# A change to a kernel

A Trainium2 kernel in raw Bass. Each change is traced through the code before it is run; then its result is given, and at the end why.

## The inputs

From the reference program:

~~~python
D_MODEL = 1024
BATCH = 1
SEQ = 1024
DEPTH = 1
DEC_BATCH = 8
DEC_SEQ = 8
PAST_LEN = 1024
PAGE_SIZE = 128
N_HEADS = 8
HEAD_DIM = 64
V_DIM = 2 * HEAD_DIM
QK_WIDTH = N_HEADS * 2 * HEAD_DIM
ATTN_WIDTH = N_HEADS * V_DIM
POOL_WINDOWS = (2, 4, 8, 16)
N_POOL_GROUPS = len(POOL_WINDOWS)
POOL_WIDTH = 1024
POOL_GROUP = POOL_WIDTH // N_POOL_GROUPS
POOL_BUF = max(POOL_WINDOWS) - 1
D_FF = 2816
CONV_W = 3
FFN_BUF = CONV_W - 1
Q_BLOCK = 128
EPS = 1e-6
NEG = -1e30
IN_WIDTH = 2 * QK_WIDTH + ATTN_WIDTH + POOL_WIDTH + 2 * D_MODEL
SPLITS = (QK_WIDTH, 2 * QK_WIDTH, 2 * QK_WIDTH + ATTN_WIDTH,
          2 * QK_WIDTH + ATTN_WIDTH + POOL_WIDTH,
          2 * QK_WIDTH + ATTN_WIDTH + POOL_WIDTH + D_MODEL)
kernel_name = "diffattn_pool_gated_hybrid_step"
~~~

The reference program's inputs, by name, type and shape:

~~~text
x_prompt: float32 [1, 1024, 1024]
x_sample: float32 [8, 8, 1024]
cache_k: float32 [1, 80, 128, 8, 128]
cache_v: float32 [1, 80, 128, 8, 128]
state_pool: float32 [1, 8, 15, 1024]
state_ffn_conv: float32 [1, 8, 2, 5632]
page_table: int32 [8, 8]
norm_mix: float32 [1, 1024]
w_in: float32 [1, 1024, 6144]
q_norm: float32 [1, 2, 64]
k_norm: float32 [1, 2, 64]
lambda_q1: float32 [1, 64]
lambda_k1: float32 [1, 64]
lambda_q2: float32 [1, 64]
lambda_k2: float32 [1, 64]
head_norm: float32 [1, 8, 128]
w_pool: float32 [1, 4, 256, 256]
pool_scale: float32 [1, 4, 256]
w_attn_branch: float32 [1, 1024, 1024]
w_pool_branch: float32 [1, 1024, 1024]
w_out: float32 [1, 1024, 1024]
norm_ffn: float32 [1, 1024]
w_up: float32 [1, 1024, 5632]
conv_w: float32 [1, 3, 5632]
conv_b: float32 [1, 5632]
w_down: float32 [1, 2816, 1024]
~~~

## The kernel

This version passes the check below. Parts that the changes do not touch are left out, as marked.

~~~python
from contextlib import ExitStack
import concourse.bass as bass
from concourse import mybir
F32 = mybir.dt.float32
F32R = mybir.dt.float32r
I32 = mybir.dt.int32
ALU = mybir.AluOpType
ACT = mybir.ActivationFunctionType
AX = mybir.AxisListType
P = 128
EPS = 1e-6
NEG = -1e30
# ... lines 13 to 19 left out
):
    D = x_prompt.shape[2]
    KT = D // P
    SEQ = x_prompt.shape[1]
    NB, NS = x_sample.shape[0], x_sample.shape[1]
    NSAMP = NB * NS
    TOK = SEQ + NSAMP
    QT = SEQ // P
    TT = QT + 1
# ... lines 29 to 35 left out
    NG, GW = w_pool.shape[1], w_pool.shape[2]
# ... lines 37 to 41 left out
    CW = 3 * P
    CHUNKS = [(0, CW), (CW, CW), (2 * CW, TOK - 2 * CW)]
# ... lines 44 to 51 left out
    def at(name, shape, dt, offset):
        n = 4
        for s in shape[1:]:
            n *= s
        assert offset >= base and offset + n <= X_END, (name, offset + n - X_END)
        return nc.alloc_sbuf_tensor_at(name, shape, dt, offset=offset)
# ... lines 58 to 97 left out
    gain_fm = const("gain_fm", [P, 16])
    act_hi = at("act_hi", [P, KT, TOK], F32R, R1)
    act_lo = at("act_lo", [P, KT, TOK], F32R, R1 + R1_BYTES // 2)
# ... lines 101 to 124 left out
    with ctx:
        PS = ctx.enter_context(nc.psum_tensor("PS", [P, 8, 512], F32))
        scores_ps = PS[:, 0:4, :].rearrange("p (c b) n -> p c (b n)", c=2)
        PJ, B_PT, B_O = 4, 6, 7
        def sem(name):
            return ctx.enter_context(nc.semaphore(name))
# ... lines 131 to 203 left out
        def pe_project(e, n, slot, s, between, first=False):
# ... lines 205 to 222 left out
        def pe_qk_transposes(e, n, slot, g, use, parts=(0, 1)):
# ... lines 224 to 323 left out
        def act_split_w(e, m, slot, piece):
# ... lines 325 to 329 left out
            e.activation(w_hi[slot][:, a:b, :, :], w_raw[:, a:b, :, :], ACT.Copy).then_inc(w_head, 1)
        def act_evac_projection(e, n, slot, s, stored):
# ... lines 332 to 334 left out
            e.activation(raw[slot][0:rows(s), s, :], PS[0:rows(s), PJ + (slot + s) % 2, 0:3 * VD],
                         ACT.Copy).then_inc(pj_free, 1)
        def act_evac_qk(e, n, slot, g, use, parts=(0, 1)):
            for part in parts:
# ... lines 339 to 341 left out
                if g < 2:
                    e.activation(dst[slot][:, 3 * g * P:3 * g * P + w], PS[:, B_O, 0:w],
                                 ACT.Copy).then_inc(b7_free, 1)
                else:
                    e.activation(dst_s[:, bass.ds(n, 1), :], PS[:, B_O, 2 * P:w].unsqueeze(1), ACT.Copy)
                    e.activation(dst[slot][:, 3 * g * P:3 * g * P + w], PS[:, B_O, 0:w],
                                 ACT.Copy).then_inc(b7_free, 1)
        def act_evac_probs(e, h, s, g):
# ... lines 350 to 352 left out
            e.activation(PTs[(PT_AT[s] + g) % 2][:, 0:w], PS[:, B_PT, 0:w], ACT.Copy).then_inc(pt_free, 1)
# ... lines 354 to 361 left out
        def act_head(e, h, slot, proj, split, stored):
            for s in range(TT):
# ... lines 364 to 393 left out
                if s >= 1:
# ... lines 395 to 398 left out
                    e.activation(osb[:, s - 1, :], PS[:, B_O, 0:VD], ACT.Copy).then_inc(b7_free, 1)
# ... lines 400 to 406 left out
        def act_phase1(e):
# ... lines 408 to 413 left out
            for t in range(TT):
                for half in range(2):
                    e.wait_ge(tr_x, 2 * t + half + 1)
                    e.activation(act_hi[:, 4 * half:4 * half + 4, t * P:t * P + rows(t)],
                                 PS[:, 2 * (t % 2) + half, :].rearrange("p (a b) -> p a b", b=P)[:, :, 0:rows(t)],
                                 ACT.Copy).then_inc(hi_x, 1)
# ... lines 420 to 437 left out
        def dve_normalize_x(e, t):
            e.wait_ge(rstd_x, t + 1)
            e.scalar_tensor_tensor(out=xt[t % 3][0:rows(t), :], in0=xt[t % 3][0:rows(t), :],
                                   scalar=rst[0:rows(t), t % 4, 0:1], in1=gain_x[0:rows(t), :],
                                   op0=ALU.mult, op1=ALU.mult).then_inc(xn_x, 1)
        def dve_tail_x(e, t):
            for half in range(2):
                e.wait_ge(hi_x, 2 * t + half + 1)
                src = PS[:, 2 * (t % 2) + half, :].rearrange("p (a b) -> p a b", b=P)[:, :, 0:rows(t)]
                e.tensor_tensor(act_lo[:, 4 * half:4 * half + 4, t * P:t * P + rows(t)], src,
                                act_hi[:, 4 * half:4 * half + 4, t * P:t * P + rows(t)].bitcast(F32),
                                ALU.subtract).then_inc(lo_x, 1)
# ... lines 450 to 455 left out
        def dve_scale_qk(e, n, slot, g):
            e.wait_ge(rstd_qk, n * 3 + g + 1)
            src = raw[slot][:, 3 * g:3 * g + 3, 0:2 * VD].rearrange("p t (c d) -> p t c d", d=HD)
            e.tensor_tensor(src, src, rs[:, 0:12].rearrange("p (t c) -> p t c", t=3).unsqueeze(3)
                            .to_broadcast([P, 3, 4, HD]), ALU.mult).then_inc(scaled_qk, 1)
        def dve_max(e, step, h, s):
# ... lines 462 to 466 left out
            e.tensor_scalar(negm[:, s % 2, :], row_max[:, s % 2, :], -SCALE, None, ALU.mult).then_inc(negm_ready, 1)
        def dve_probs(e, step, h, s):
# ... lines 469 to 474 left out
            e.scalar_tensor_tensor(out=E[b][:, 0, 0:n], in0=E[b][:, 1, 0:n], scalar=rden[:, b, 1:2],
                                   in1=E[b][:, 0, 0:n], op0=ALU.mult, op1=ALU.add).then_inc(p_ready, 1)
# ... lines 477 to 538 left out
        def pool_gain_qk(e, n, slot, g):
            e.wait_ge(scaled_qk, n * 3 + g + 1)
            part = raw[slot][:, 3 * g:3 * g + 3, 0:2 * VD]
            e.tensor_tensor(part, part, gain_qk[:, :].unsqueeze(1).to_broadcast([P, 3, 2 * VD]),
                            ALU.mult).then_inc(gained_qk, 1)
        def pool_split_w(e, m, slot, piece):
            a, b = SPLITS[piece]
            e.wait_ge(w_head, m * 3 + piece + 1)
            e.tensor_tensor(w_lo[slot][:, a:b, :, :], w_raw[:, a:b, :, :],
                            w_hi[slot][:, a:b, :, :].bitcast(F32), ALU.subtract).then_inc(w_tail, 1)
# ... lines 549 to 621 left out
        def sp_load_w(e, m):
            for x in range(3):
                e.dma_start(w_raw[:, :, x, :], w_in_v[:, :, bass.ds(m * VD + x * D, VD)]).then_inc(w_ld, 16)
        def sp_store_kv(e, h, slot):
            e.wait_ge(gained_qk, h * 3 + 3)
            for dst_p, dst_s, x in ((k_prompt, k_sample, 1), (v_prompt, v_sample, 2)):
                e.dma_start(dst_p[0, 0][:, bass.ds(h, 1), :].rearrange("(t p) a d -> p t (a d)", p=P),
                            raw[slot][:, 0:QT, x * VD:(x + 1) * VD]).then_inc(kv_st[slot], 16)
                e.dma_start(dst_s[0][:, :, bass.ds(h, 1), :].rearrange("b q a d -> (b q) (a d)"),
                            raw[slot][0:NSAMP, QT, x * VD:(x + 1) * VD]).then_inc(kv_st[slot], 16)
# ... lines 632 to 636 left out
        def sp_phase1(e):
# ... lines 638 to 661 left out
            fm_load(e, 0, gate_cols(0), lambda: e.wait_ge(w_tail, 3 * NH))
# ... lines 663 to 669 left out
        R2U = R3 + fit(KT, TOK)
        R2 = R2U + fit(KT, TOK)
# ... lines 672 to 717 left out
        N_FILL = N_FP + KT
        N_U, N_GP, N_PL, N_PB, N_AB, N_UP = N_FILL, N_FILL + KT, 3 * KT, 4 * KT, 5 * KT, 6 * KT
# ... lines 720 to 728 left out
        def pe_chunk(e, p, between):
            n, c = divmod(p, NC)
            use = NH * TT + p
            if c == 0:
                e.wait_ge(fw_tail, n + 1)
            e.wait_ge(pj_free, use + 1)
            c0, cw = CHUNKS[c]
# ... lines 736 to 742 left out
        def act_chunk(e, p):
            n, c = divmod(p, NC)
            use = NH * TT + p
            c0, cw = CHUNKS[c]
# ... lines 747 to 752 left out
            e.activation(dst, PS[:, PJ + use % 2, 0:cw], ACT.Copy).then_inc(pj_free, 1)
            if c == NC - 1 and n + 2 <= N_U:
                fm_head(e, n + 2, n % 2)
# ... lines 756 to 759 left out
        def pool_chunk(e, p):
            n, c = divmod(p, NC)
            if c == NC - 1 and n + 2 <= N_U:
                fm_tail(e, n + 2, n % 2)
                e.wait_ge(fw_tail, n + 3)
        def sp_chunk(e, p):
            n, c = divmod(p, NC)
            if c == 0 and n >= 1 and n + 2 <= N_U:
                fm_load(e, n + 2, gate_cols(n + 2) if n + 2 < N_U else w_in_cols(COL_U))
# ... lines 769 to 773 left out
        def pe_key_page(e, b, j):
            g = b * NPG + j
            e.wait_ge(k_ld[g % RK], 16 * (g // RK + 1))
            for odd in range(2):
                idx = 2 * j + odd
                e.wait_ge(kt_copied, b * KT_PER + idx - 1 if idx else b * KT_PER)
# ... lines 780 to 785 left out
        def pe_page_scores(e, b, j):
# ... lines 787 to 789 left out
            for odd in range(2):
                idx = 2 * j + odd
                e.wait_ge(kt_copied, b * KT_PER + idx + 1)
                for q in range(HG):
                    ins = e.matmul(PS[4 * NS * q:4 * NS * (q + 1), B_S + j // HALF_PG, j % HALF_PG * PAGE:(j % HALF_PG + 1) * PAGE],
                                   queries(b, 2 * q + odd), ktp[idx % 4][:, q * PAGE:(q + 1) * PAGE],
                                   start=odd == 0, stop=odd == 1)
                ins.then_inc(sc_half, 1)
        def pe_new_scores(e, b):
            for odd in range(2):
                for q in range(HG):
                    h = 2 * q + odd
                    ins = e.matmul(PS[4 * NS * q:4 * NS * (q + 1), B_NEW, 0:NSAMP], queries(b, h), kT_s[:, h, :],
# ... lines 803 to 855 left out
        def act_store(e, b, par, h):
            e.dma_start(o_dram[bass.ds(SEQ + b * NS, NS), h * VD:(h + 1) * VD],
                        os_sb[par][h // 2 * 4 * NS + h % 2 * NS:, h % 2 * VD:(h % 2 + 1) * VD][0:NS, :]).then_inc(os_st[par], 16)
        def act_key_page(e, b, j):
            for odd in range(2):
                idx = 2 * j + odd
                e.wait_ge(kt_full, b * KT_PER + idx + 1)
                if b * KT_PER + idx >= 4:
                    e.wait_ge(sc_half, b * KT_PER + idx - 3)
                e.activation(ktp[idx % 4][:, :], PS[:, B_KT + odd, :], ACT.Copy).then_inc(kt_copied, 1)
        def act_sample_exp(e, b):
            par = b % 2
            e.wait_ge(snm_ready, b + 1)
            e.activation(es[par][:, 0:PASTK], PS[:, B_S:B_S + 2, :].rearrange("p a b -> p (a b)"), ACT.Exp,
                         bias=snm[:, par, :], scale=SCALE, accum_out=sden[:, par, 0:1])
            e.activation(es[par][:, PASTK:PASTK + NSAMP], s_new[:, par, :], ACT.Exp,
                         bias=snm[:, par, :], scale=SCALE, accum_out=sden[:, par, 1:2]).then_inc(es_done, 1)
        def act_take_values(e, b):
            e.wait_ge(os_st[b % 2], b // 2 * (16 * NH) + 1)
            e.wait_ge(os_full, b + 2)
            e.activation(os_sb[b % 2][:, :], PS[:, B_OS, 0:2 * VD], ACT.Copy).then_inc(os_copied, 1)
# ... lines 877 to 897 left out
        def dve_keys(e, step, b):
            par = b % 2
            e.wait_ge(sc_new, b + 1)
            e.tensor_tensor(s_new[:, par, :], PS[:, B_NEW, 0:NSAMP], window[:, NSAMP - NS - b * NS:2 * NSAMP - NS - b * NS],
# ... lines 902 to 909 left out
            e.tensor_scalar(snm[:, par, :], smax[:, par, 2:3], -SCALE, None, ALU.mult).then_inc(snm_ready, 1)
# ... lines 911 to 913 left out
            step(e.tensor_tensor(sden[:, par, 3:4], sden[:, par, 3:4], coef[:, :], ALU.mult))
            e.tensor_scalar(pick_r[par][:, :], pick[:, 0:NH * NS], sden[:, par, 3:4], None, ALU.mult).then_inc(pick_done, 1)
# ... lines 916 to 921 left out
        def dve_phase2(e, step):
            e.wait_ge(kt_full, 1)
            step(e.memset(window[:, :], NEG))
            step(e.tensor_copy(window[:, NSAMP - NS:NSAMP], new_mask[:, :]))
            for i in range(2):
                step(e.memset(es[i][:, PASTK + NSAMP:PASTK + PAGE], 0.0))
            step(e.memset(v_new[NSAMP:P, :], 0.0))
# ... lines 929 to 960 left out
        def sp_load_page(e, g, ring, sems, cache):
            page = e.value_load(pgt[0:1, g:g + 1], min_val=0, max_val=NPHYS - 1)
            e.dma_start(ring[g % len(ring)][:, :], cache[0, bass.ds(page, 1)].rearrange("a p h d -> (a p) (h d)")
# ... lines 964 to 972 left out
        def sp_load_new_values(e):
            e.dma_start(v_new[0:NSAMP, :], v_sample[0].rearrange("b q h d -> (b q) (h d)")).then_inc(vn_ld, 16)
        def after_first(j):
            return not (isinstance(j, int) and j == 0)
# ... lines 977 to 999 left out
                if step in CHUNK_AT:
                    sp_chunk(e, CHUNK_AT[step])
        r = Region(STREAM, RING)
        fw_raw = r("fw_raw", [P, KT, P])
        fw_hi, fw_lo, fw_at = [], [], []
        for i in range(2):
            fw_at.append(r.at)
# ... lines 1007 to 1013 stand in the diff
        sig_p = at("sig_p", [P, KT, TOK], F32, R3)
        UE = BUF + SEQ + NB * (BUF + NS)
        r = Region(R2U, R2)
        u_ext = [r(f"u_ext{i}", [P, UE]) for i in range(2)]
        u_sum = [r(f"u_sum{i}", [P, UE]) for i in range(2)]
        u_col = [r(f"u_col{i}", [P, NSAMP + BUF]) for i in range(2)]
        sp_rows = r("sp_rows", [NB * BUF, D])
        u_rows = r("u_rows", [NSAMP + BUF, D])
        gain_rows = at("gain_rows", [2 * KT, P], F32, RING + 2 * fit(D))
        r = Region(RING + fit(D), RING + 2 * fit(D))
        conv_rows = [r(f"conv_rows{i}", [4 * FT, P]) for i in range(2)]
        ffn_rows = r("ffn_rows", [P, 6, P])
# ... lines 1026 to 1031 stand in the diff
        st_col = [r(f"st_col{i}", [P, 4, 2 + 2 * NB]) for i in range(2)]
        fw_ld = sem("fw_ld")
        fw_head = sem("fw_head")
        fw_tail = sem("fw_tail")
        fm_full = sem("fm_full")
        fm_free = sem("fm_free")
        prep_ld = sem("prep_ld")
        sp_ld = sem("sp_ld")
# ... lines 1040 to 1043 left out
        pre_copied = sem("pre_copied")
        u_ready = sem("u_ready")
        d_done = sem("d_done")
        ucol_ready = sem("ucol_ready")
        ur_full = sem("ur_full")
        ur_copied = sem("ur_copied")
        ur_st = sem("ur_st")
        gp_done = sem("gp_done")
# ... lines 1052 to 1058 stand in the diff
        scaled_o = sem("scaled_o")
        o_tr = sem("o_tr")
        ot_done = sem("ot_done")
        o_head = sem("o_head")
        o_tail = sem("o_tail")
        sa_ld = [sem(f"sa_ld{i}") for i in range(2)]
        sa_done = sem("sa_done")
        m_sum = sem("m_sum")
# ... lines 1067 to 1072 left out
        def fm_done(e, n):
            e.wait_ge(fm_full, n + 3)
        def fm_parts(slot):
            b = 3 * slot
            return ((PS[:, b:b + 2, 0:CW], 0, 2 * CW), (PS[:, b + 2:b + 3, 0:TOK - 2 * CW], 2 * CW, TOK))
        def cols(tile, lo, hi):
            v = tile[:, lo:hi]
# ... lines 1080 to 1117 stand in the diff
                for kt in range(KT):
                    for w, x, first, last in ((fw_hi, hi, True, False), (fw_hi, lo, False, False), (fw_lo, hi, False, True)):
                        ins = e.matmul(PS[:, 3 * slot + c, 0:cw], w[slot][:, kt, :], x[:, kt, c0:c0 + cw],
                                       start=first and kt == 0, stop=last and kt == KT - 1)
            ins.then_inc(fm_full, 1)
        def pairs(e, n0, body):
            with e.Fori(0, KT // 2) as i:
                for slot in range(2):
                    body(n0 + i * 2 + slot, i * 2 + slot, slot)
        def o_index(idx):
            return QT if idx == 0 else idx - 1
        def pe_o_transposes(e, idx, n_rows):
            e.wait_ge(scaled_o, idx + 1)
            for half in range(2):
                e.wait_ge(ot_done, idx * 2)
                for j in range(4):
                    h = 4 * half + j
                    ins = e.transpose(PS[:, 6 + half, j * P:j * P + n_rows], o_tile[0:n_rows, h * P:(h + 1) * P],
                                      ident[0:n_rows, 0:n_rows])
                ins.then_inc(o_tr, 1)
        def pe_phase3(e):
# ... lines 1139 to 1150 left out
            def u_rows_transpose(m):
# ... lines 1152 to 1154 left out
                e.transpose(PS[0:NSAMP + BUF, 7, 0:P], u_col[m % 2][:, :], ident[:, :]).then_inc(ur_full, 1)
# ... lines 1156 to 1160 left out
            for m in range(KT):
                pe_fm_tile(e, N_U + m, m % 2, act_hi, act_lo)
# ... lines 1163 to 1166 left out
                else:
                    u_rows_transpose(m - 1)
                if m + 1 < KT:
                    prefix_transpose(m + 1)
            pe_fm_tile(e, N_GP, 0, act_hi, act_lo)
            u_rows_transpose(KT - 1)
            pe_fm_tile(e, N_GP + 1, 1, act_hi, act_lo)
# ... lines 1174 to 1189 stand in the diff
        def act_phase3(e):
            phase2_over(e)
            e.wait_ge(prep_full, 1)
            for m in range(KT):
                n = N_U + m
                fm_head(e, n + 1, 1 - m % 2)
                if m == 0:
# ... lines 1197 to 1202 left out
                samples = ext[:, BUF + SEQ:UE].rearrange("p (b x) -> p b x", b=NB)
                e.wait_ge(pre_full, m + 1)
                e.activation(samples[:, :, 0:BUF], PS[:, 6, 0:NB * BUF].rearrange("p (b x) -> p b x", b=NB),
                             ACT.Copy).then_inc(pre_copied, 1)
                fm_done(e, n)
                b = 3 * (m % 2)
                e.activation(ext[:, BUF:BUF + 2 * CW].rearrange("p (a b) -> p a b", a=2), PS[:, b:b + 2, 0:CW], ACT.Copy)
                e.activation(ext[:, BUF + 2 * CW:BUF + SEQ], PS[:, b + 2, 0:SEQ - 2 * CW], ACT.Copy).then_inc(u_ready, 1)
                e.activation(samples[:, :, BUF:BUF + NS],
                             PS[:, b + 2, SEQ - 2 * CW:TOK - 2 * CW].rearrange("p (b x) -> p b x", b=NB),
                             ACT.Copy).then_inc(fm_free, 1)
                if m:
                    act_u_rows(e, m - 1)
                if m < N_FP:
                    e.activation(sig_p[:, m, :], sig_p[:, m, :], ACT.Sigmoid)
            def gate(n, m, slot):
                fm_done(e, n)
                for ps, lo, hi in fm_parts(slot):
                    ins = e.activation(cols(sig_p[:, m, :], lo, hi), ps, ACT.Sigmoid)
                ins.then_inc(fm_free, 1)
# ... lines 1223 to 1257 stand in the diff
                e.wait_ge(m_sum, m + 1)
                e.activation(flat(m_hi, m), sa_ring[slot][:, :], ACT.Copy).then_inc(m_head, 1)
            def act_sig_a(pair, slot):
                e.wait_ge(sa_ld[slot], pair * 16 + 16)
                e.activation(sa_ring[slot][:, :], sa_ring[slot][:, :], ACT.Sigmoid).then_inc(sa_done, 1)
            act_sig_a(0, 0)
            with e.Fori(0, KT // 2 - 1) as i:
                for slot in range(2):
                    merged_head(N_AB + i * 2 + slot, i * 2 + slot, slot, i)
            merged_head(N_UP - 2, KT - 2, 0, KT // 2 - 1)
            fm_head(e, N_UP, 0)
            fm_done(e, N_UP - 1)
# ... lines 1270 to 1272 left out
            e.activation(m_hi[:, KT - 1, :], sa_ring[1][:, :], ACT.Copy).then_inc(m_head, 1)
        def act_u_rows(e, m):
            e.wait_ge(ur_full, m + 1)
            e.activation(u_rows[:, m * P:(m + 1) * P], PS[0:NSAMP + BUF, 7, 0:P], ACT.Copy).then_inc(ur_copied, 1)
        def dve_pool_tile(e, step, m):
            e.wait_ge(u_ready, m + 1)
            e.wait_ge(fm_free, N_U + m + 3)
# ... lines 1280 to 1287 left out
            e.scalar_tensor_tensor(out=dT[:, m, 0:SEQ], in0=s[:, BUF:BUF + SEQ], scalar=1.0 / win,
                                   in1=ext[:, BUF:BUF + SEQ], op0=ALU.mult, op1=ALU.subtract)
            v = s[:, BUF + SEQ:UE].rearrange("p (b x) -> p b x", b=NB)
            x = ext[:, BUF + SEQ:UE].rearrange("p (b x) -> p b x", b=NB)
            step(e.scalar_tensor_tensor(out=dT[:, m, SEQ:TOK].rearrange("p (b x) -> p b x", b=NB),
                                        in0=v[:, :, BUF:BUF + NS], scalar=1.0 / win, in1=x[:, :, BUF:BUF + NS],
                                        op0=ALU.mult, op1=ALU.subtract))
            w = win - 1
            step(e.tensor_tensor(dT[:, m, 0:w], s[:, BUF:BUF + w], inv_cnt[:, 0:w], ALU.mult))
# ... lines 1297 to 1302 stand in the diff
                            ALU.add).then_inc(sumsq_o, 1)
            e.wait_ge(rstd_o, idx + 1)
            v = o.rearrange("p (h d) -> p h d", h=NH)
            e.tensor_tensor(v, v, rst[0:n_rows, 0, 0:NH].unsqueeze(2).to_broadcast([n_rows, NH, VD]), ALU.mult).then_inc(scaled_o, 1)
        def dve_take_o(e, idx, n_rows, c0):
            e.wait_ge(o_tr, idx * 2 + 2)
# ... lines 1309 to 1315 stand in the diff
            e.tensor_copy(gain_fm[:, KT:2 * KT], PS[:, 7, KT:2 * KT])
            e.tensor_copy(conv_c[:, :, :].rearrange("p a b -> p (a b)"), PS[:, 7, 2 * KT:PREP7])
            pre = ffn_pre[:, :, :, :].rearrange("p a b c -> p (a b c)")
            e.tensor_copy(pre[:, 0:4 * P], PS[:, 6, :])
            e.tensor_copy(pre[:, 4 * P:4 * P + 3 * P // 2], PS[:, 7, PREP7:PREP7 + 3 * P // 2]).then_inc(prep_done, 1)
            for i in range(2):
                e.wait_ge(ga_st[i], 16 * KT // 2)
# ... lines 1323 to 1340 stand in the diff
                step.n = n0 + i * 2
                for slot in range(2):
                    m = i * 2 + slot
                    dve_normalize_o(e, step, m + 1)
                    fm_done(e, N_PB + m)
                    for ps, lo, hi in fm_parts(slot):
                        v = cols(flat(sig_p, m), lo, hi)
                        ins = e.tensor_tensor(v, ps, v, ALU.mult)
# ... lines 1349 to 1359 stand in the diff
                e.wait_ge(sa_done, m + 1)
                for ps, lo, hi in fm_parts(slot):
                    v = cols(sa, lo, hi)
                    ins = e.tensor_tensor(v, ps, v, ALU.mult)
                ins.then_inc(fm_free, 1)
                between(0)
                e.wait_ge(fm_free, N_AB + m + 3)
# ... lines 1367 to 1369 left out
                e.tensor_tensor(flat(m_lo, m), sa[:, :], flat(m_hi, m).bitcast(F32),
                                ALU.subtract).then_inc(m_tail, 1)
# ... lines 1372 to 1376 left out
        def dve_d_tail(e, kt):
            e.wait_ge(d_head, kt + 1)
            e.tensor_tensor(act_lo[:, kt, :], dT[:, kt, :], act_hi[:, kt, :].bitcast(F32),
                            ALU.subtract).then_inc(d_tail, 1)
        def pool_phase3(e, step):
# ... lines 1382 to 1387 left out
            for m in range(KT):
                fm_tail(e, N_U + m + 1, 1 - m % 2)
                e.wait_ge(u_ready, m + 1)
                e.wait_ge(fm_free, N_U + m + 3)
                if m >= 2:
                    e.wait_ge(ur_full, m - 1)
                x = u_ext[m % 2]
                e.tensor_copy(u_col[m % 2][:, 0:NSAMP].rearrange("p (b q) -> p b q", b=NB),
                              x[:, BUF + SEQ:UE].rearrange("p (b x) -> p b x", b=NB)[:, :, BUF:BUF + NS]
                              ).then_inc(ucol_ready, 1)
# ... lines 1398 to 1405 stand in the diff
                step.n = n0 + i * 4
                for slot in range(2):
                    m = i * 2 + slot
                    pool_rstd_o(e, step, m + 1)
                    fm_tail(e, N_PB + m + 1, 1 - slot)
            step.n = n0 + 2 * KT
            pairs(e, N_AB, lambda n, m, slot: fm_tail(e, n + 1, 1 - slot))
        def pool_rstd_o(e, step, idx):
            e.wait_ge(sumsq_o, idx + 1)
# ... lines 1415 to 1417 left out
        UR_STORES = 1 + NB + 1
        def w_in_cols(c):
            return w_in_v[:, :, bass.ds(c, P)]
        def matrix_cols(w):
            v = w[0].rearrange("(kt p) n -> p kt n", p=P)
            return lambda c: v[:, :, bass.ds(c, P)]
# ... lines 1424 to 1441 left out
        def sp_phase3(e):
            phase2_over(e)
            e.dma_start(sp_rows[:, :], state_pool[0].rearrange("b r n -> (b r) n")).then_inc(sp_ld, 16)
            e.dma_start(o_tile[0:NSAMP, :], o_dram[SEQ:TOK, :]).then_inc(o_ld, 16)
            e.dma_start(pool_sample[0, :, 0:BUF - NS, :], state_pool[0, :, NS:BUF, :]).then_inc(ur_st, 16)
            for m in range(1, KT):
                fm_load(e, N_U + m, w_in_cols(COL_U + m * P))
            for i in range(2):
                fm_load(e, N_GP + i, w_in_cols(COL_GP + (N_FP + i) * P))
            e.wait_ge(ur_copied, KT)
# ... lines 1452 to 1459 stand in the diff
                e.dma_start(o_tile[:, :], o_dram[bass.ds(i * P, P), :]).then_inc(o_ld, 16)
                fm_load(e, N_PB + 1 + i, matrix_cols(w_pool_branch)(P + i * P))
            e.wait_ge(o_tr, 2 * TT - 2)
            e.dma_start(o_tile[:, :], o_dram[SEQ - P:SEQ, :]).then_inc(o_ld, 16)
            fm_load(e, N_AB, matrix_cols(w_attn_branch)(0))
            for i in range(2):
                e.wait_ge(ga_st[i], 16 * KT // 2)
            e.wait_ge(o_tr, 2 * TT)
            for m in range(2):
                e.dma_start(sa_ring[m][:, :], ga_dram[:, m, :]).then_inc(sa_ld[m], 16)
            fm_load(e, N_AB + 1, matrix_cols(w_attn_branch)(P))
            def load_behind_merge(i, slot):
                e.wait_ge(m_sum, i + 1)
                e.dma_start(wo_raw[:, bass.ds(i, 1), :], w_out[0, bass.ds(i * P, P), :].unsqueeze(1)).then_inc(wo_ld, 16)
                e.wait_ge(m_tail, i + 1)
                e.dma_start(sa_ring[slot][:, :].unsqueeze(1), ga_dram[:, bass.ds(i + 2, 1), :]).then_inc(sa_ld[slot], 16)
            with e.Fori(0, KT // 2 - 1) as k:
                for slot in range(2):
                    fm_load(e, N_AB + 2 + k * 2 + slot, matrix_cols(w_attn_branch)(2 * P + (k * 2 + slot) * P))
                    load_behind_merge(k * 2 + slot, slot)
            fm_load(e, N_UP, matrix_cols(w_up)(0))
# ... lines 1481 to 1484 left out
        wo_raw = at("wo_raw", [P, KT, D], F32, R3)
        x1 = at("x1", [P, TT, D], F32, R2U - fit(TT, D))
        wo_hi = at("wo_hi", [P, KT, D], F32R, R1)
        wo_lo = at("wo_lo", [P, KT, D], F32R, R1 + fit(KT, D))
        gain_h = at("gain_h", [P, D], F32, R1 + 2 * fit(KT, D))
        xn = at("xn", [P, D], F32, RING)
# ... lines 1491 to 1504 left out
        def pe_phase4(e):
            for t in range(TT):
                if t < 2:
                    e.wait_ge(fm_free, N_UP + 1 + t)
                if t >= 2:
                    e.wait_ge(x1_done, t - 1)
                for kt in range(KT):
# ... lines 1512 to 1516 left out
                    for a, w, first, last in ((m_h, wo_hi, True, False), (m_h, wo_lo, False, False), (m_l, wo_hi, False, True)):
                        for half in range(2):
                            ins = e.matmul(PS[0:rows(t), 2 * (t % 2) + half, :], a, w[:, kt, half * 512:(half + 1) * 512],
                                           start=first and kt == 0, stop=last and kt == KT - 1)
# ... lines 1521 to 1533 left out
        def h_half(t, half):
            ps = PS[:, 6 + half, :].rearrange("p (a b) -> p a b", b=P)[:, :, 0:rows(t)]
            s = (slice(None), slice(4 * half, 4 * half + 4), slice(t * P, t * P + rows(t)))
            return ps, m_hi[s], m_lo[s]
        def act_wo_head(e, kt):
# ... lines 1539 to 1541 left out
            e.activation(wo_hi[:, kt, :], wo_raw[:, kt, :], ACT.Copy).then_inc(wo_head, 1)
        def dve_wo_tail(e, kt):
            e.wait_ge(wo_head, kt + 1)
            e.tensor_tensor(wo_lo[:, kt, :], wo_raw[:, kt, :], wo_hi[:, kt, :].bitcast(F32),
                            ALU.subtract).then_inc(wo_tail, 1)
        def act_phase4(e):
            for kt in range(2, KT):
                act_wo_head(e, kt)
            for t in range(TT + 1):
# ... lines 1551 to 1556 left out
                if t:
                    for half in range(2):
                        e.wait_ge(tr_h, 2 * (t - 1) + half + 1)
                        ps, hi, _ = h_half(t - 1, half)
                        e.activation(hi, ps, ACT.Copy).then_inc(hi_h, 1)
        def dve_phase4(e, step):
# ... lines 1563 to 1566 left out
            for t in range(TT):
                e.wait_ge(wo_full, t + 1)
                if t == QT:
                    e.memset(x1[NSAMP:P, t, :], 0.0)
# ... lines 1571 to 1575 left out
                e.scalar_tensor_tensor(out=xn[0:rows(t), :], in0=x1[0:rows(t), t, :], scalar=rst[0:rows(t), t % 4, 0:1],
                                       in1=gain_h[0:rows(t), :], op0=ALU.mult, op1=ALU.mult).then_inc(xn_h, 1)
            dve_h_tail(e, TT - 1)
        def dve_h_tail(e, t):
            for half in range(2):
                e.wait_ge(hi_h, 2 * t + half + 1)
                ps, hi, lo = h_half(t, half)
                e.tensor_tensor(lo, ps, hi.bitcast(F32), ALU.subtract).then_inc(lo_h, 1)
# ... lines 1584 to 1596 left out
        FE = 2 + SEQ + NB * (2 + NS)
        FC = FE - 2
        r = Region(R1, X0)
        f_hi = [r(f"f_hi{i}", [P, TOK + NSAMP], F32R) for i in range(4)]
        f_lo = [r(f"f_lo{i}", [P, SEQ], F32R) for i in range(4)]
# ... lines 1602 to 1605 left out
        r = Region(RING, R2U - fit(TT, D))
# ... lines 1607 to 1627 left out
        def each_unit(e, body, last):
# ... lines 1629 to 1634 left out
            last(UNITS, 1)
        def samples(tile, rows_):
            return tile[:, 2 + SEQ:FE].rearrange("p (b x) -> p b x", b=NB)[:, :, rows_]
# ... lines 1638 to 1640 left out
        def down_uses(j):
            tiles = [("tile", *down_tile(u)) for u in range(2 * TT)]
            states = [("states", None, None)]
            return tiles[:4] + states + tiles[4:] if isinstance(j, int) and j == UNITS - 1 else tiles + states
        wd_last = [(fw_hi[k][:, :, :].rearrange("p a b -> p (a b)"), fw_lo[k][:, :, :].rearrange("p a b -> p (a b)"))
                   for k in range(2)]
        def down_weights(j, k):
            return wd_last[k] if isinstance(j, int) and j == UNITS - 1 else (wd_hi[k][:, :], wd_lo[k][:, :])
        def pe_down(e, j, par):
            e.wait_ge(st_copied, 4 * j + 4)
            waited = False
            for u, (what, t, half) in enumerate(down_uses(j)):
# ... lines 1653 to 1658 left out
                else:
# ... lines 1660 to 1663 left out
                    for k in range(2):
                        f_h = f_hi[2 * par + k][:, t * P:(t + 1) * P]
                        w_h, w_l = down_weights(j, k)
                        terms = ((f_h, w_h, True, False), (f_h, w_l, False, t == QT))
                        if t < QT:
                            terms += ((f_lo[2 * par + k][:, t * P:(t + 1) * P], w_h, False, True),)
                        for a, w, first, last in terms:
                            ins = e.matmul(PS[:, bank, :], a, w[:, half * 512:(half + 1) * 512],
                                           start=first and k == 0, stop=last and k == 1)
                ins.then_inc(dn_full, 1)
        def pe_phase5(e):
            def before_chunk(c):
# ... lines 1676 to 1678 left out
                elif c == 1:
# ... lines 1680 to 1682 left out
            def unit(j, par, end):
                for q in range(4):
                    if q == 0 and not after_first(j):
                        pe_fm_tile_by_chunk(e, N_UP, 0, m_hi, m_lo, before_chunk)
                    else:
                        pe_fm_tile(e, N_UP + 4 * j + q, q % 2, m_hi, m_lo)
# ... lines 1689 to 1691 left out
        def act_f_head(e, j, par, k):
            e.wait_ge(prod_ready, 2 * j + k + 1)
            i = 2 * par + k
            e.activation(f_hi[i][:, 0:SEQ], f_c[1][:, 0:SEQ], ACT.Copy)
            e.activation(f_hi[i][:, SEQ:TOK].rearrange("p (b x) -> p b x", b=NB), samples(f_c[1], slice(0, NS)),
                         ACT.Copy).then_inc(f_head, 1)
        def act_phase5(e):
            e.wait_ge(f_zeros, 1)
            def unit(j, par, end):
                for q in range(4):
                    x = 4 * j + q
                    n = N_UP + x
                    if q < 3 or not end:
                        fm_head(e, n + 1, (q + 1) % 2)
# ... lines 1706 to 1712 left out
                    if q >= 2 and not end:
# ... lines 1714 to 1716 left out
                        e.activation(wd_hi[k][:, :], wd_raw[:, :], ACT.Copy).then_inc(wd_head, 1)
                    if after_first(j) or q >= 2:
                        e.wait_ge(conv_done, x - 1)
                    fm_done(e, n)
                    ext, b = f_ext[q % 2], 3 * (q % 2)
                    e.activation(ext[:, 2:2 + 2 * CW].rearrange("p (a b) -> p a b", a=2), PS[:, b:b + 2, 0:CW], ACT.Copy)
                    e.activation(ext[:, 2 + 2 * CW:2 + SEQ], PS[:, b + 2, 0:SEQ - 2 * CW], ACT.Copy)
                    e.activation(samples(ext, slice(2, 2 + NS)),
                                 PS[:, b + 2, SEQ - 2 * CW:TOK - 2 * CW].rearrange("p (b x) -> p b x", b=NB),
                                 ACT.Copy).then_inc(fm_free, 1)
                    a = (q % 2) * FT + 2 * j + q // 2
                    pre = ffn_pre[:, :, :, :].rearrange("p a b c -> p (a b) c")[:, bass.ds(a, 1), :]
                    e.activation(samples(ext, slice(0, 2)), pre.rearrange("p a (b r) -> p (a b) r", b=NB),
                                 ACT.Copy).then_inc(ext_ready, 1)
                    if end and q == 3:
                        act_wd_last(e, j, 0)
            def act_wd_last(e, j, k):
                e.wait_ge(wd_ld, (2 * j + k) * 16 + 16)
                fm_done(e, N_UP + 4 * j + 2 + k)
                e.activation(wd_last[k][0], wd_raw[:, :], ACT.Copy).then_inc(wd_head, 1)
            def last(j, par):
# ... lines 1738 to 1742 left out
            e.activation(y_part[0:NSAMP, :], x1[NSAMP:P, QT, :], ACT.Copy).then_inc(y_upper, 1)
# ... lines 1744 to 1759 left out
        def dve_product(e, j, par, k, between=lambda: None):
            e.wait_ge(silu_done, 2 * j + k + 1)
            e.wait_ge(conv_done, 4 * j + 2 * k + 2)
            e.tensor_tensor(f_c[1][:, 0:FC], f_c[1][:, 0:FC], f_c[0][:, 0:FC], ALU.mult).then_inc(prod_ready, 1)
# ... lines 1764 to 1767 left out
            e.tensor_tensor(f_hi[i][:, TOK:TOK + NSAMP].rearrange("p (b x) -> p b x", b=NB), samples(f_c[1], slice(0, NS)),
                            f_hi[i][:, SEQ:TOK].bitcast(F32).rearrange("p (b x) -> p b x", b=NB),
                            ALU.subtract).then_inc(f_tail, 1)
        def dve_down(e, j, par, first=0, end=None):
            for u, (what, t, half) in list(enumerate(down_uses(j)))[first:end]:
# ... lines 1773 to 1782 left out
                if u == 7 and isinstance(j, int) and j == UNITS - 1:
                    e.wait_ge(y_upper, 1)
                    e.tensor_tensor(x1[0:NSAMP, QT, :], x1[0:NSAMP, QT, :], y_part[0:NSAMP, :], ALU.add).then_inc(y_added, 1)
# ... lines 1786 to 1807 left out
        def pool_phase5(e, step):
# ... lines 1809 to 1811 left out
            def unit(j, par, end):
                for q in range(4):
# ... lines 1814 to 1816 left out
                    if q >= 2:
                        e.wait_ge(wd_head, 2 * j + q - 1)
                        w_h, w_l = wd_last[q - 2] if end else (wd_hi[q - 2][:, :], wd_lo[q - 2][:, :])
                        e.tensor_tensor(w_l, wd_raw[:, :], w_h.bitcast(F32), ALU.subtract).then_inc(wd_tail, 1)
            each_unit(e, unit, lambda j, par: None)
        w_up_cols = matrix_cols(w_up)
        def sp_wait_states(e, j):
            e.wait_ge(dn_free, j * DOWN_USES + (7 if isinstance(j, int) and j == UNITS - 1 else 2 + DOWN_USES))
# ... lines 1825 to 1830 left out
        def sp_load_down(e, kt):
            if after_first(kt):
                e.wait_ge(wd_tail, kt)
            e.dma_start(wd_raw[:, :], w_down[0, bass.ds(kt * P, P), :]).then_inc(wd_ld, 16)
# ... lines 1835 to 1929 left out
~~~

## The check

Each version is built for the chip and then run in the instruction-level simulator with its race detector on. The run must end, and the outputs must be finite and agree with the reference within bounds. A version can fail by a data race, a semaphore race, a deadlock, NaN or inf, wrong values, a read of memory that it has not written, or a refusal by the build. The simulator fills memory that was never written with NaN and refuses most reads of bytes that still belong to an earlier tile.

## Change 1, to the kernel above

~~~diff
--- before.py
+++ after.py
@@ -1007,7 +1007,8 @@
             fw_hi.append(r(f"fw_hi{i}", [P, KT, P], F32R))
             fw_lo.append(r(f"fw_lo{i}", [P, KT, P], F32R))
         dT = at("dT", [P, KT, TOK], F32, R2)
-        oT = at("oT", [P, KT, TOK], F32, R2)
+        po_hi = at("po_hi", [P, KT, TOK], F32R, R2)
+        po_lo = at("po_lo", [P, KT, TOK], F32R, R2U)
         m_hi = at("m_hi", [P, KT, TOK], F32R, R2)
         sa_ring = [at(f"sa_ring{i}", [P, TOK], F32, RING + i * fit(TOK)) for i in range(2)]
         m_lo = at("m_lo", [P, KT, TOK], F32R, R2U)
@@ -1026,6 +1027,7 @@
         r = Region(RING, R3)
         o_tile = r("o_tile", [P, D])
         o_sq = r("o_sq", [P, D])
+        o_tmp = o_sq[:, :].rearrange("p (h t) -> p h t", h=KT)
         r = Region(late_at, R1)
         conv_c = r("conv_c", [P, 4, 2 * FT])
         ffn_pre = r("ffn_pre", [P, 6, 8, NB * 2])
@@ -1052,7 +1054,6 @@
         d_head = sem("d_head")
         d_tail = sem("d_tail")
         po_head = sem("po_head")
-        po_tail = sem("po_tail")
         o_ld = sem("o_ld")
         sumsq_o = sem("sumsq_o")
         rstd_o = sem("rstd_o")
@@ -1080,38 +1081,56 @@
             return v.rearrange("p (a b) -> p a b", a=2 if lo == 0 else 1)
         def flat(tile, m):
             return tile[:, bass.ds(m, 1), :].rearrange("p a t -> p (a t)")
+        POOL_LOADS = 2
+        def weights(n):
+            return n if isinstance(n, int) and n < N_PB else n - (KT - POOL_LOADS)
         def fm_load(e, n, src, also_wait=None):
             if not (isinstance(n, int) and n == 0):
-                e.wait_ge(fw_tail, n)
+                e.wait_ge(fw_tail, weights(n))
             if also_wait is not None:
                 also_wait()
             e.dma_start(fw_raw[:, 0:src.shape[1], :], src).then_inc(fw_ld, 16)
         def fm_head(e, n, slot, kts=KT):
-            e.wait_ge(fw_ld, n * 16 + 16)
+            e.wait_ge(fw_ld, weights(n) * 16 + 16)
             if isinstance(n, int) and n < N_FILL + 2:
                 if n >= 2:
                     e.wait_ge(pj_full, NH * TT + NC * (n - 1))
+            elif isinstance(n, int) and n == N_PB:
+                fm_done(e, N_PL + KT // 2 - 1)
             else:
                 fm_done(e, n - 2)
             e.activation(fw_hi[slot][:, 0:kts, :], fw_raw[:, 0:kts, :], ACT.Copy).then_inc(fw_head, 1)
         def fm_tail(e, n, slot, kts=KT):
-            e.wait_ge(fw_head, n + 1)
+            e.wait_ge(fw_head, weights(n) + 1)
             e.tensor_tensor(fw_lo[slot][:, 0:kts, :], fw_raw[:, 0:kts, :],
                             fw_hi[slot][:, 0:kts, :].bitcast(F32), ALU.subtract).then_inc(fw_tail, 1)
-        def pe_fm_tile(e, n, slot, hi, lo, k0=0, kts=KT, ready=None):
-            e.wait_ge(fw_tail, n + 1)
+        def pe_fm_tile(e, n, slot, hi, lo, ready=None):
+            e.wait_ge(fw_tail, weights(n) + 1)
             e.wait_ge(fm_free, n + 1)
-            for kt in range(kts):
+            for kt in range(KT):
                 if ready is not None:
-                    e.wait_ge(ready, k0 + kt + 1)
+                    ready(kt)
                 for w, x, first, last in ((fw_hi, hi, True, False), (fw_hi, lo, False, False), (fw_lo, hi, False, True)):
                     for c, (c0, cw) in enumerate(CHUNKS):
-                        ins = e.matmul(PS[:, 3 * slot + c, 0:cw], w[slot][:, kt, :],
-                                       x[:, k0 + kt, c0:c0 + cw],
-                                       start=first and kt == 0, stop=last and kt == kts - 1)
+                        ins = e.matmul(PS[:, 3 * slot + c, 0:cw], w[slot][:, kt, :], x[:, kt, c0:c0 + cw],
+                                       start=first and kt == 0, stop=last and kt == KT - 1)
+            ins.then_inc(fm_full, 1)
+        def pe_pool_map(e, m):
+            g, load = m // 2, m // (KT // POOL_LOADS)
+            n, slot = N_PL + m, m % 2
+            e.wait_ge(fw_tail, N_PL + load + 1)
+            e.wait_ge(fm_free, n + 1)
+            w_h, w_l = [t[load][:, :, :].rearrange("p (k a) b -> p k (a b)", a=2) for t in (fw_hi, fw_lo)]
+            for k in range(2):
+                kt = 2 * g + k
+                e.wait_ge(d_tail, kt + 1)
+                for w, x, first, last in ((w_h, act_hi, True, False), (w_h, act_lo, False, False), (w_l, act_hi, False, True)):
+                    for c, (c0, cw) in enumerate(CHUNKS):
+                        ins = e.matmul(PS[:, 3 * slot + c, 0:cw], w[:, g % 2 * 2 + k, slot * P:(slot + 1) * P],
+                                       x[:, kt, c0:c0 + cw], start=first and k == 0, stop=last and k == 1)
             ins.then_inc(fm_full, 1)
         def pe_fm_tile_by_chunk(e, n, slot, hi, lo, before_chunk):
-            e.wait_ge(fw_tail, n + 1)
+            e.wait_ge(fw_tail, weights(n) + 1)
             e.wait_ge(fm_free, n + 1)
             for c, (c0, cw) in enumerate(CHUNKS):
                 before_chunk(c)
@@ -1174,16 +1193,17 @@
             e.wait_ge(ur_copied, KT)
             pe_o_transposes(e, 0, NSAMP)
             for m in range(KT):
-                pe_fm_tile(e, N_PL + m, m % 2, act_hi, act_lo, k0=m // 2 * 2, kts=2, ready=d_tail)
+                pe_pool_map(e, m)
             for m in range(2):
-                pe_fm_tile(e, N_PB + m, m, act_hi, act_lo, ready=po_tail)
+                pe_fm_tile(e, N_PB + m, m, po_hi, po_lo,
+                           ready=(lambda kt: e.wait_ge(fm_free, N_PL + kt + 3)) if m == 0 else None)
                 pe_o_transposes(e, m + 1, P)
             with e.Fori(0, KT // 2 - 1) as i:
                 for slot in range(2):
-                    pe_fm_tile(e, N_PB + 2 + i * 2 + slot, slot, act_hi, act_lo)
+                    pe_fm_tile(e, N_PB + 2 + i * 2 + slot, slot, po_hi, po_lo)
                     pe_o_transposes(e, i * 2 + slot + 3, P)
-            for m in range(2):
-                pe_fm_tile(e, N_AB + m, m, act_hi, act_lo, ready=o_tail)
+            pe_fm_tile_by_chunk(e, N_AB, 0, act_hi, act_lo, lambda c: e.wait_ge(o_tail, min(3 * c + 4, TT)))
+            pe_fm_tile(e, N_AB + 1, 1, act_hi, act_lo)
             with e.Fori(0, KT // 2 - 1) as i:
                 for slot in range(2):
                     pe_fm_tile(e, N_AB + 2 + i * 2 + slot, slot, act_hi, act_lo)
@@ -1223,35 +1243,31 @@
             fm_head(e, N_GP + 1, 1)
             gate(N_GP, KT - 2, 0)
             act_u_rows(e, KT - 1)
-            fm_head(e, N_PL, 0, 2)
+            fm_head(e, N_PL, 0)
             gate(N_GP + 1, KT - 1, 1)
             e.wait_ge(d_done, KT)
-            for kt in range(4):
-                e.activation(act_hi[:, kt, :], dT[:, kt, :], ACT.Copy).then_inc(d_head, 1)
-            for g in range(NG):
-                n = N_PL + 2 * g
-                fm_head(e, n + 1, 1, 2)
-                if g < NG - 2:
-                    for kt in (2 * g + 4, 2 * g + 5):
-                        e.activation(act_hi[:, kt, :], dT[:, kt, :], ACT.Copy).then_inc(d_head, 1)
-                for k in range(2):
-                    m = 2 * g + k
-                    fm_done(e, n + k)
-                    for ps, lo, hi in fm_parts(k):
-                        ins = e.activation(cols(dT[:, m, :], lo, hi), ps, ACT.Copy,
-                                           scale=gain_fm[:, KT + m:KT + m + 1])
-                    ins.then_inc(fm_free, 1)
-                    if k == 0:
-                        fm_head(e, n + 2, 0, 2 if g < NG - 1 else KT)
-                for k in range(2):
-                    m = 2 * g + k
-                    e.wait_ge(fm_free, n + k + 3)
-                    e.activation(act_hi[:, m, :], dT[:, m, :], ACT.Copy).then_inc(po_head, 1)
-            pairs(e, N_PB, lambda n, m, slot: fm_head(e, n + 1, 1 - slot))
-            e.wait_ge(ot_done, 2 * TT)
-            fm_done(e, N_AB - 1)
-            for kt in range(KT):
-                e.activation(act_hi[:, kt, :], oT[:, kt, :], ACT.Copy).then_inc(o_head, 1)
+            def d_parts(kts):
+                for kt in kts:
+                    e.activation(act_hi[:, kt, :], dT[:, kt, :], ACT.Copy).then_inc(d_head, 1)
+            d_parts(range(5))
+            for m in range(KT):
+                fm_done(e, N_PL + m)
+                for ps, lo, hi in fm_parts(m % 2):
+                    ins = e.activation(cols(po_hi[:, m, :], lo, hi), ps, ACT.Copy, scale=gain_fm[:, KT + m:KT + m + 1])
+                ins.then_inc(po_head, 1)
+                d_parts(range(m + 5, min(m + 6, KT)))
+                if m == 0:
+                    fm_head(e, N_PL + 1, 1)
+                if m == KT // 2:
+                    fm_head(e, N_PB, 0)
+            def o_part(idx, n_rows, c0):
+                e.wait_ge(ot_done, idx * 2 + 2)
+                e.activation(act_hi[:, :, bass.ds(c0, n_rows)], o_tmp[:, :, 0:n_rows], ACT.Copy).then_inc(o_head, 1)
+            def o_behind(n, m, slot):
+                fm_head(e, n + 1, 1 - slot)
+                o_part(m + 1, P, m * P)
+            o_part(0, NSAMP, SEQ)
+            pairs(e, N_PB, o_behind)
             def merged_head(n, m, slot, pair):
                 fm_head(e, n + 1, 1 - slot)
                 act_sig_a(pair + slot, 1 - slot)
@@ -1297,6 +1313,8 @@
             e.tensor_tensor(dT[:, m, 0:w], dT[:, m, 0:w], ext[:, BUF:BUF + w], ALU.subtract).then_inc(d_done, 1)
         def dve_normalize_o(e, step, idx, n_rows=P):
             e.wait_ge(o_ld, idx * 16 + 16)
+            if not (isinstance(idx, int) and idx == 0):
+                e.wait_ge(o_tail, idx)
             o, s = o_tile[0:n_rows, :], sst[0:n_rows, 0, 0:NH]
             step(e.tensor_tensor(o_sq[0:n_rows, :], o, o, ALU.mult))
             e.tensor_reduce(s, o_sq[0:n_rows, :].rearrange("p (h d) -> p h d", h=NH), AX.X,
@@ -1309,7 +1327,10 @@
             for half in range(2):
                 ps = PS[:, 6 + half, :].rearrange("p (a b) -> p a b", a=4)[:, :, 0:n_rows]
                 g = gain_fm[:, 4 * half:4 * half + 4].unsqueeze(2).to_broadcast([P, 4, n_rows])
-                e.tensor_tensor(oT[:, 4 * half:4 * half + 4, bass.ds(c0, n_rows)], ps, g, ALU.mult).then_inc(ot_done, 1)
+                e.tensor_tensor(o_tmp[:, 4 * half:4 * half + 4, 0:n_rows], ps, g, ALU.mult).then_inc(ot_done, 1)
+            e.wait_ge(o_head, idx + 1)
+            e.tensor_tensor(act_lo[:, :, bass.ds(c0, n_rows)], o_tmp[:, :, 0:n_rows],
+                            act_hi[:, :, bass.ds(c0, n_rows)].bitcast(F32), ALU.subtract).then_inc(o_tail, 1)
         def dve_phase3(e, step):
             e.wait_ge(prep_full, 1)
             e.tensor_scalar(gain_fm[:, 0:KT], PS[:, 7, 0:KT], 1.0 - LAMBDA_INIT, None, ALU.mult)
@@ -1323,18 +1344,19 @@
             for m in range(KT):
                 dve_pool_tile(e, step, m)
             dve_normalize_o(e, step, 0, NSAMP)
-            for kt in range(4):
+            e.wait_ge(ur_st, UR_STORES * 16)
+            for kt in range(5):
                 dve_d_tail(e, kt)
-            for g in range(NG):
-                if g < NG - 2:
-                    dve_d_tail(e, 2 * g + 4)
-                    dve_d_tail(e, 2 * g + 5)
-                for k in range(2):
-                    m = 2 * g + k
-                    e.wait_ge(po_head, m + 1)
-                    e.tensor_tensor(act_lo[:, m, :], dT[:, m, :], act_hi[:, m, :].bitcast(F32),
-                                    ALU.subtract).then_inc(po_tail, 1)
-            e.wait_ge(po_tail, KT)
+            for m in range(KT):
+                e.wait_ge(po_head, m + 1)
+                for ps, lo, hi in fm_parts(m % 2):
+                    ins = e.scalar_tensor_tensor(out=cols(po_lo[:, m, :], lo, hi), in0=ps,
+                                                 scalar=gain_fm[:, KT + m:KT + m + 1],
+                                                 in1=cols(po_hi[:, m, :].bitcast(F32), lo, hi),
+                                                 op0=ALU.mult, op1=ALU.subtract)
+                ins.then_inc(fm_free, 1)
+                if m + 5 < KT:
+                    dve_d_tail(e, m + 5)
             dve_take_o(e, 0, NSAMP, SEQ)
             n0 = step.n
             with e.Fori(0, KT // 2) as i:
@@ -1349,11 +1371,6 @@
                     ins.then_inc(fm_free, 1)
                     dve_take_o(e, m + 1, P, m * P)
             step.n = n0 + KT
-            for kt in range(KT):
-                e.wait_ge(o_head, kt + 1)
-                e.tensor_tensor(act_lo[:, kt, :], oT[:, kt, :], act_hi[:, kt, :].bitcast(F32),
-                                ALU.subtract).then_inc(o_tail, 1)
-            e.wait_ge(ur_st, UR_STORES * 16)
             def merge(m, slot, between=lambda kt: None):
                 sa = sa_ring[slot]
                 fm_done(e, N_AB + m)
@@ -1398,8 +1415,8 @@
                 e.tensor_copy(u_col[m % 2][:, NSAMP:NSAMP + BUF], x[:, SEQ:SEQ + BUF]).then_inc(ucol_ready, 1)
             fm_tail(e, N_GP + 1, 1)
             pool_rstd_o(e, step, 0)
-            for m in range(KT):
-                fm_tail(e, N_PL + m, m % 2, 2)
+            for k in range(POOL_LOADS):
+                fm_tail(e, N_PL + k, k)
             fm_tail(e, N_PB, 0)
             n0 = step.n
             with e.Fori(0, KT // 2) as i:
@@ -1452,8 +1469,10 @@
             e.dma_start(pool_prompt[0, 0], u_rows[NSAMP:NSAMP + BUF, :]).then_inc(ur_st, 16)
             for b in range(NB):
                 e.dma_start(pool_sample[0, b, BUF - NS:BUF, :], u_rows[b * NS:(b + 1) * NS, :]).then_inc(ur_st, 16)
-            for m in range(KT):
-                fm_load(e, N_PL + m, w_pool[0, m // 2].rearrange("(kt p) n -> p kt n", p=P)[:, :, m % 2 * P:(m % 2 + 1) * P])
+            for k in range(POOL_LOADS):
+                e.wait_ge(fw_tail, N_PL + k)
+                e.dma_start(fw_raw[:, :, :].rearrange("p (k a) b -> p k (a b)", a=2),
+                            w_pool[0, 2 * k:2 * k + 2].rearrange("g (kt p) n -> p (g kt) n", p=P)).then_inc(fw_ld, 16)
             fm_load(e, N_PB, matrix_cols(w_pool_branch)(0))
             with e.Fori(0, KT - 1) as i:
                 e.wait_ge(o_tr, i * 2 + 2)
~~~

### Trace

1. Hunks in order.
- `oT` goes. `po_hi` (F32R) at R2 and `po_lo` at R2U arrive.
- `o_tmp` is a view of `o_sq`, seen as [128, 8, 128].
- The semaphore `po_tail` goes.
- `weights(n)` renumbers loads. `fm_load`, `fm_head`, `fm_tail` and `pe_fm_tile` use it, and `pe_pool_map` is new.
- PE: pool maps use `pe_pool_map`, N_PB reads `po_hi`/`po_lo`, and N_AB goes by chunk on `o_tail`.
- ACT: writes `po_hi`, runs `d_parts` five deep, and splits o per token tile in `o_part`.
- DVE: `dve_normalize_o` waits `o_tail`. `dve_take_o` writes `o_tmp` and `act_lo`. `po_lo` comes from PSUM, and the `ur_st` wait moves up.
- Pool: two tails replace eight.
- SP: two pool weight loads replace eight.

2. Numbers: KT=8, TT=9, TOK=1088, chunks 384/384/320. N_PL, N_PB, N_AB, N_UP are 24, 32, 40, 48. `COL_GP + (N_FP + i) * P` for two tiles gives N_FP=6, so N_U=14 and N_GP=22.

3. Does the load count stay consistent? Loads 0..23 are as before and the pool loads are 24 and 25. `weights(32)` is 26, so `fm_load(N_PB)` waits `fw_tail` 26, meaning tails 0..25. `fm_head(N_PB)` waits `fw_ld` 27*16. N_AB maps to 34 and N_UP to 42. Loop expressions take the subtracting branch, and every printed one is at N_PB or later. The count agrees.

4. Pool weight layout. `fw_raw` seen as [128, 4, 256] receives `w_pool[0, 2k:2k+2]` as (g kt)=4 by n=256, p=128. Map m=0 reads row 0+k, columns 0:128 of load 0. m=3 has g=1, row 2+k, columns 128:256. m=7 has g=3, load 1, row 2+k, columns 128:256. These are the former slices `[:, :, m % 2 * P:(m % 2 + 1) * P]` of `w_pool[0, m // 2]`.

5. Is a weight slot overwritten too soon? `fm_head(N_PL, 0)` waits tile 22, the last user of slot 0. `fm_head(N_PL + 1, 1)` waits tile 23. `fm_head(e, N_PB, 0)` waits `fm_done(N_PL + 3)`, after which maps 4..7 use load 1 only. `fm_head(N_PB+1, 1)` waits `fm_done(N_PB - 1)`, map 7. Each slot is free by then.

6. `po_hi` lies on `dT`. ACT writes row m after `fm_done(N_PL + m)`. Map m had waited `d_tail` up to 2*(m//2)+2, which is above m. For m=0 that is 2, for m=5 it is 6, for m=7 it is 8. Row m of `dT` was thus already read by ACT and DVE.

7. `d_parts`: ACT makes rows 0..4, then 5, 6, 7 at m=0, 1, 2. DVE mirrors this with `m + 5 < KT`. Map 4 needs `d_tail` 6, given after m=1 or earlier. There is no cycle.

8. `po_lo` covers `u_ext`, `u_sum`, `u_col`, `sp_rows` and `u_rows`. Is a store still reading? The moved `e.wait_ge(ur_st, UR_STORES * 16)` precedes the writes. The row stores follow `ur_copied` 8, which follows PE's last `u_col` transpose and Pool's copies. DVE itself is the reader of `u_sum`. The store wait together with the `po_head` chain covers the region.

9. PSUM sharing: ACT reads the slot's banks and increments `po_head` on its last instruction. DVE waits `po_head` m+1, reads the same banks, then increments `fm_free`. Map m+2 needs `fm_free` N_PL+m+3. ACT's increments up to 26 precede `po_head`, so the two incrementers of `fm_free` are ordered. The DVE instruction has one PSUM tensor input and one SBUF input, both on partition 0, which is legal by the Trainium skill's PSUM page.

10. N_PB: `fm_free` 33 covers `po_lo` rows 0..6, and `ready(7)` waits 34. `m_hi` and `m_lo` are written only after N_AB tiles complete, when N_PB reads are over.

11. o splitting, first trip: PE transposes idx 0 before the maps. DVE takes it after the map loop and ACT's `o_part(0)` waits `ot_done` 2. `act_hi` and `act_lo` are free because map 7 is done. Middle trip m=3: DVE normalizes idx 4 after `o_tail` 4, PE runs tile 35 then transposes idx 4, DVE writes `o_tmp`, ACT reads it at `ot_done` 10, and DVE reads it after `o_head` 5. ACT's preceding `fm_head` needs load N_PB+4, which SP issues after `o_tr` 8 and tail N_PB+3. Both come earlier, so no cycle.

12. N_AB by chunk: the waits are `o_tail` 4, 7, 9, covering tokens 0..383, 0..767 and all, with idx 0 being the samples. The token counts match.

13. Last trip, m=7: PE's transposes of idx 8 raise `o_tr` to 18. Only then does DVE pass `e.wait_ge(o_tr, idx * 2 + 2)` and write `o_tmp` through `e.tensor_tensor(o_tmp[:, 4 * half:4 * half + 4, 0:n_rows], ps, g, ALU.mult)`. ACT then reads all 4096 bytes per partition, and DVE reads them again before `o_tail` 9.

14. Who else owns those bytes? `r = Region(RING, R3)` gives `o_tile` at RING (4096 bytes) and `o_sq` at RING+4096..8192. `sa_ring` sits at `RING + i * fit(TOK)`, 4352 bytes each: `sa_ring[0]` reaches 256 bytes into `o_sq`, and `sa_ring[1]` covers the rest of it.

15. When does SP fill `sa_ring`? The unchanged lines are `e.wait_ge(o_tr, 2 * TT)` and then `e.dma_start(sa_ring[m][:, :], ga_dram[:, m, :])`. The earlier waits are `ga_st`, and `fw_tail` 34 inside `fm_load(N_AB)`, whose last tail is that of N_PB+7, done by Pool before trip 7. None waits `ot_done`, `o_head` or `o_tail` for idx 8.

16. Did this hold before? `o_sq` was then last read by the reduce ahead of `scaled_o`, hence ahead of `o_tr` 18, and the transposed result went to `oT`. Now one increment, `o_tr` 18, releases both the DMA write and the DVE write of the same bytes. `sa_ld` orders ACT's sigmoid after the DMA but does not hold the DMA back. No printed line closes this.

17. Weighing: weight numbering, `po_hi`, `po_lo`, PSUM and the waits of the o loop hold. The last token tile's `o_tmp` is unordered with SP's loads of `sa_ring[0]` and `sa_ring[1]` on every schedule. Wrong values could follow, but the race detector should report the conflict first. The forecast is a data race in SBUF at the end of the N_PB loop.

Verdict before the run: it fails with a data race (chance of passing: 4 in 100).

### Result

The version failed with a data race.

~~~text
RaceCondition: Single-core race (core 0)
WRITE(o_sq_157) without proper synchronization with prior op WRITE(sa_ring0_140) that updates sa_ld0 to 16, but this WRITE only waited on sa_ld0 >= 0. The prior op is SDMA packets on HWDGE queue of SP (qSPDynamicHW) engines 0,1,2,3,4,5,6,7,8,9,10,11,12,13,14,15 (#282 on engine 0).
Prior Instruction I-2357 :  SP DMACopy wait:S[o_tr]>=18 out=[dt.float32@sa_ring0_140_set:[[1088, 128], [1, 1088]]] in=[dt.float32@ga_scratch_set:[[8704, 128], [1, 1088]]] queue=qSPDynamicHW mode=Copy oob_is_err=True cce_op=AluOpType.bypass single_packet=False ant_dge_precooked=True  update:S[sa_ld0]+=16
Current Instruction I-6860 : DVE TensorTensor wait:S[o_tr]>=R[DVE_tmp_6857] out=[dt.float32@o_sq_157_set:[[1024, 128], [1, 512]]] in=[dt.float32@PS_set+3072:[[4096, 128], [1, 512]], dt.float32@gain_fm_73_set:[[16, 128], [1, 4], [0, 128]]] op=AluOpType.mult  update:S[ot_done]++1
~~~

## Trying a fix

Steps 14 to 16 found it: I-2357, SP's `sa_ring0` load, and I-6860, DVE's `o_sq` write through `o_tmp`, both hang on `o_tr` 18. SP needs the final `o_tail`, 9, which follows ACT's and DVE's reads; `sa_ring[1]` shares that wait.

~~~diff
--- before.py
+++ after.py
@@ -1484,5 +1484,5 @@
             for i in range(2):
                 e.wait_ge(ga_st[i], 16 * KT // 2)
-            e.wait_ge(o_tr, 2 * TT)
+            e.wait_ge(o_tail, TT)
             for m in range(2):
                 e.dma_start(sa_ring[m][:, :], ga_dram[:, m, :]).then_inc(sa_ld[m], 16)
~~~

`o_tail` 9 follows DVE's last read of `o_tmp`, ACT's read through `o_head` 9 and PE's transposes through `o_tr` 18, so both loads come after every use of `o_tile` and `o_sq`. The new risk is a cycle, but the last trip needs only the N_AB weights, which SP loads before this wait, and ACT's first sigmoid comes after that trip. No space changes. A left-out wait on the old load numbering remains the main doubt. Chance of passing: 88 in 100.

The patched version passed the check.

The pass confirms that waiting for `o_tail` 9 leaves no conflict the check sees, with no deadlock; the patched version was not run on a chip. It cures the fault and keeps the change. It gives up the overlap of the `sa_ring` loads, and of the N_AB+1 load behind them, with the last trip's o tail. "needs only the N_AB weights": that trip also needs the last `o_tile` load, likewise issued before the wait. The doubt about old load numbering rested on left-out lines.

## Why change 1 failed

A buffer's bytes may be handed to a new owner only when something, such as a semaphore, orders the new owner's first access after the old owner's last one, reads included. That `o_sq` and `sa_ring` share bytes is taken from the code's layout. Before the change the last read of `o_sq` was the reduce ahead of `scaled_o`, hence ahead of the last transposes, and the result went to `oT`.

A chip could be harmed too: the Trainium skill's overview calls unsynchronised concurrent access to the same memory a real hazard.

The trace in hindsight. The forecast was right, for the right cause. Steps 13, 14 and 16 decided it, and they hold. So does the conclusion of step 15, but its list of earlier waits is incomplete: SP also waits `o_tr` 16, in `e.wait_ge(o_tr, 2 * TT - 2)`, which does not cover idx 8 either. Recounted: `weights(40)` is 34, so `fm_load(N_AB)` waits only for tails through N_PB+7. The shared bytes of `o_sq` and `sa_ring[0]` are 4352 - 4096 = 256. The message confirms the `sa_ring[0]` pair; the `sa_ring[1]` pair in step 17 was not reported, though the same new wait covers it. The patched version's pass agrees with the closures in steps 3 to 12 as far as the check sees. The byte sizes in step 14 take `fit(TOK)` as 4352, and its definition is left out.

To carry over. When a scratch buffer gains a later use, compare its last read with the wait that releases every buffer laid over the same bytes, including unchanged DMA loads on another queue. A semaphore that marked the old last use may now be the one that starts the new write.
